# A change to a kernel

A Trainium2 kernel in Tile. Each change is traced through the code before it is run; then its result is given, and at the end why.

## The inputs

From the reference program:

~~~python
D_MODEL = 1024
BATCH = 1
SEQ = 1024
DEPTH = 1
DEC_BATCH = 8
DEC_SEQ = 1
PAST_LEN = 512
PAGE_SIZE = 128
HEAD_DIM = 64
N_HEADS_A = (D_MODEL // 2) // HEAD_DIM
D_A = N_HEADS_A * HEAD_DIM
D_B = D_MODEL // 4
D_C = D_MODEL // 4
D_MIX = D_A + D_B + D_C
D_IN = 3 * D_A + 2 * D_B + D_C
DILATED = ((128, 1), (512, 4), (2048, 16))
WINDOW_MAX = 2048
BLK = 128
CONV_WIDTH = 31
POOL_WINDOWS = (2, 4, 8, 16)
POOL_GROUP = D_C // len(POOL_WINDOWS)
POOL_PREFIX = max(POOL_WINDOWS) - 1
NUM_BUCKETS = 32
MAX_EXACT = NUM_BUCKETS // 2
REL_MAX_DIST = WINDOW_MAX
D_FF = ((8 * D_MODEL // 3 + 255) // 256) * 256
EPS = 1e-6
NEG_INF = -1e30
kernel_name = 'hybrid_dilated_conv_pool_decoder_step'
_drawn_inputs = setup_inputs
def setup_inputs(seed: int = 0) -> dict:
    key = jax.random.key(seed)
    ks = jax.random.split(key, 32)
    f32 = jnp.float32
    def nrm(k, shape, scale):
        return jax.random.normal(k, shape, f32) * scale
    w_buf = min(WINDOW_MAX, PAST_LEN)
    return {
        'x_prompt': nrm(ks[0], (BATCH, SEQ, D_MODEL), 1.0),
        'x_sample': nrm(ks[1], (DEC_BATCH, DEC_SEQ, D_MODEL), 1.0),
        'cache_attn_k': nrm(ks[2], (DEPTH, DEC_BATCH, w_buf, N_HEADS_A, HEAD_DIM), 1.0),
        'cache_attn_v': nrm(ks[3], (DEPTH, DEC_BATCH, w_buf, N_HEADS_A, HEAD_DIM), 1.0),
        'cache_conv': nrm(ks[4], (DEPTH, DEC_BATCH, CONV_WIDTH - 1, D_B), 0.5),
        'cache_pool': nrm(ks[5], (DEPTH, DEC_BATCH, POOL_PREFIX, D_C), 1.0),
        'rel_bias': nrm(ks[6], (NUM_BUCKETS, N_HEADS_A), 0.5),
        'g_ffn1': 1.0 + nrm(ks[7], (DEPTH, D_MODEL), 0.05),
        'w_ffn1_gu': nrm(ks[8], (DEPTH, D_MODEL, 2 * D_FF), D_MODEL ** -0.5),
        'w_ffn1_down': nrm(ks[9], (DEPTH, D_FF, D_MODEL), D_FF ** -0.5),
        'g_mix': 1.0 + nrm(ks[10], (DEPTH, D_MODEL), 0.05),
        'w_in': nrm(ks[11], (DEPTH, D_MODEL, D_IN), D_MODEL ** -0.5),
        'g_q': 1.0 + nrm(ks[12], (DEPTH, HEAD_DIM), 0.05),
        'g_k': 1.0 + nrm(ks[13], (DEPTH, HEAD_DIM), 0.05),
        'conv_w': nrm(ks[14], (DEPTH, CONV_WIDTH, D_B), CONV_WIDTH ** -0.5),
        'conv_b': nrm(ks[15], (DEPTH, D_B), 0.02),
        'conv_ln_g': 1.0 + nrm(ks[16], (DEPTH, D_B), 0.05),
        'conv_ln_b': nrm(ks[17], (DEPTH, D_B), 0.02),
        'conv_pw': nrm(ks[18], (DEPTH, D_B, D_B), D_B ** -0.5),
        'pool_w': nrm(ks[19], (DEPTH, len(POOL_WINDOWS), POOL_GROUP, POOL_GROUP), POOL_GROUP ** -0.5),
        'pool_scale': 1.0 + nrm(ks[20], (DEPTH, D_C), 0.1),
        'w_out': nrm(ks[21], (DEPTH, D_MIX, D_MODEL), D_MIX ** -0.5),
        'g_ffn2': 1.0 + nrm(ks[22], (DEPTH, D_MODEL), 0.05),
        'w_ffn2_gu': nrm(ks[23], (DEPTH, D_MODEL, 2 * D_FF), D_MODEL ** -0.5),
        'w_ffn2_down': nrm(ks[24], (DEPTH, D_FF, D_MODEL), D_FF ** -0.5),
    }
def setup_inputs(seed=0):
    import zlib
    import numpy as np
    out = dict(_drawn_inputs(seed))
    spreads = {}
    factors = {'g_q': 8.0, 'conv_b': 5.749, 'conv_ln_g': 3.266, 'conv_ln_b': 8.0, 'g_ffn2': 3.114}
    for name, (base, spread) in spreads.items():
        noise = np.random.default_rng([zlib.crc32(name.encode()), seed]).standard_normal(out[name].shape)
        drawn = base * np.exp(spread * noise) if base else spread * noise
        out[name] = __import__('jax').numpy.asarray(drawn.astype(out[name].dtype))
    for name, factor in factors.items():
        out[name] = (out[name] * factor).astype(out[name].dtype)
    return out
~~~

## The kernel

This version passes the check below. Parts that the changes do not touch are left out, as marked.

~~~python
import math
import numpy as np
import concourse.bass as bass
import concourse.tile as tile
from concourse import mybir
F32 = mybir.dt.float32
F32R = mybir.dt.float32r
AF = mybir.ActivationFunctionType
ALU = mybir.AluOpType
PSUM = bass.MemoryType.PSUM
DRAM = bass.MemoryType.DRAM
P = 128
D = 1024
KT = D // P
SEQ = 1024
NS = 8
T = SEQ + NS
CW = T // 3
CH = [slice(i * CW, (i + 1) * CW) for i in range(3)]
FF = 2816
NF = FF // P
PAST = 512
EPS = 1e-6
NEG = -1e30
NEAR = list(range(PAST - 128, PAST))
FAR = list(range(0, PAST - 128, 4))
# ... lines 27 to 33 stand in the diff
                  / np.float32(math.log(128)) * np.float32(16)).astype(np.int32)
    return np.where(d < 16, d, np.minimum(large, 31))
def _count(d):
    return ((d >= 0) & (d <= 128)) * 1 + ((d >= 0) & (d <= 512) & (d % 4 == 0)) + ((d >= 0) & (d % 16 == 0))
def _rows(d):
    d = np.asarray(d)
    m = np.zeros((33, d.size), np.float32)
    c = _count(d)
    ok = d >= 0
    m[_bucket(np.maximum(d, 0))[ok], np.arange(d.size)[ok]] = 1.0
    m[32] = np.where(c > 0, np.log(np.maximum(c, 1)), NEG).astype(np.float32)
    return m
def _constants():
    out = {}
    e = np.zeros((P, 3, P), np.float32)
    e[:, 0] = np.eye(P)
# ... lines 50 to 56 stand in the diff
        s[64:, t, 2 * t + 1] = 1.0 / 64
        b[[2 * t, 32 + 2 * t], t, :64] = 1.0
        b[[2 * t + 1, 33 + 2 * t], t, 64:] = 1.0
    out["c_sel"] = s
    out["c_bc"] = b
    out["c_rel"] = np.concatenate([_rows(1023 - np.arange(1152)), _rows(np.arange(1152) - 127)], axis=1)
    out["c_srel"] = _rows(PAST - np.array(NEAR + FAR + [PAST]))
    hm = np.zeros((P, 528), np.float32)
# ... lines 65 to 107 left out
    put("gq", np.tile(a["g_q"][0], 2)[:, None])
# ... lines 109 to 132 left out
class Trunk:
    def __init__(self, tc, io):
        self.tc, self.nc, self.io = tc, tc.nc, io
    def run(self):
        tc = self.tc
        with tc.tile_pool(name="cst", bufs=1) as self.cst, \
                tc.tile_pool(name="pgs", bufs=NPG) as self.pgs, \
                tc.tile_pool(name="wr", bufs=NWR) as self.wrp, \
                tc.tile_pool(name="wh", bufs=NWH) as self.whp, \
                tc.tile_pool(name="tmp", bufs=NTMP) as self.tmp, \
                tc.tile_pool(name="dr", bufs=1, space=DRAM) as self.dr, \
                tc.tile_pool(name="ps", bufs=8, space=PSUM) as self.psp:
            self.body()
    def pg(self, name, dt=F32):
        return self.pgs.tile([P, PG], dt, tag="pg", name=name)
    def wpage(self, name, dt=F32):
        return self.whp.tile([P, D], dt, tag="wh", name=name)
    def t(self, name, w=CW, dt=F32):
        return self.tmp.tile([P, w], dt, tag="t", name=name)
    def ps(self):
        return self.psp.tile([P, 512], F32, tag="ps", name="ps")
    def hi(self, out, src):
        self.nc.scalar.activation(out, src, AF.Copy)
    def lo(self, out, src, hi, eng=None):
        (eng or self.nc.vector).tensor_tensor(out, src, hi.bitcast(F32), op=ALU.subtract)
    def unit(self, src, eng=None, n=D):
        nc = self.nc
        raw = self.wrp.tile([P, D], F32, tag="wr", name="wr")
        nc.sync.dma_start(raw[:, :n], src)
        hi = self.whp.tile([P, D], F32R, tag="wh", name="whi")
        lo = self.whp.tile([P, D], F32R, tag="wh", name="wlo")
# ... lines 164 to 169 stand in the diff
        for i, (wh, wl, xh, xl) in enumerate(pairs):
            mm(out, wh, xh, start=i == 0, stop=False)
            mm(out, wh, xl, start=False, stop=False)
            mm(out, wl, xh, start=False, stop=i == n - 1)
    def v(self, name, i=0):
        k = VEC[name] + i
        return self.vec[:, k:k + 1]
    def scaled(self, h, g, k, c):
        nc = self.nc
        src = h[k][:, CH[c]]
        xh, xl = self.xh[k][:, CH[c]], self.xl[k][:, CH[c]]
        nc.scalar.activation(xh, src, AF.Copy, scale=self.v(g, k))
        nc.vector.scalar_tensor_tensor(xl, src, self.v(g, k), xh.bitcast(F32), op0=ALU.mult, op1=ALU.subtract)
    def square(self, h, k, c, direct=False):
# ... lines 184 to 190 stand in the diff
            sq = nxt
        self.part[c] = sq
        acc = self.acc
        def total():
            if k < n:
                acc[c] = self.ps()[:, :CW]
            nc.tensor.matmul(acc[c], self.mat[:, 1, :], sq, start=k < n, stop=k == KT - 1)
            if k == KT - 1:
                sd = self.t("sd")
                nc.scalar.activation(sd, acc[c], AF.Sqrt, bias=self.eps)
                nc.vector.reciprocal(self.r[:, CH[c]], sd)
        if k % n == n - 1:
            self.late.append(total)
            if direct:
                self.flush()
    def new_x(self):
        self.xh = [self.pg("xh", F32R) for _ in range(KT)]
        self.xl = [self.pg("xl", F32R) for _ in range(KT)]
        self.acc = [None] * 3
        self.part = [None] * 3
    def proj(self, w, c, out):
        hi, lo = w
# ... lines 213 to 219 stand in the diff
        groups, f = [], 0
        for size in [1] + [2] * 9 + [3]:
            groups.append(list(range(f, f + size)))
            f += size
        def load_gu(f):
            if f < NF:
                gu_w[f] = [self.unit(wgu[f, s]) for s in range(2)]
        def gu(f):
            w = gu_w.pop(f)
            if f == 0:
                for k in range(KT):
# ... lines 231 to 233 left out
            mh, ml = self.pg("mh", F32R), self.pg("ml", F32R)
            for c in range(3):
                pg, pu = self.ps(), self.ps()
                self.proj(w[0], c, pg[:, :CW])
                self.proj(w[1], c, pu[:, :CW])
                if f == 0:
                    self.flush()
                    if c < 2:
                        for k in range(KT):
# ... lines 243 to 246 left out
                r = self.r[:, CH[c]]
                nc.vector.tensor_tensor(sg, pg[:, :CW], r, op=ALU.mult)
                nc.scalar.activation(sg, sg, AF.Silu)
                nc.vector.tensor_tensor(m, pu[:, :CW], sg, op=ALU.mult)
                nc.gpsimd.tensor_tensor(m, m, r, op=ALU.mult)
# ... lines 252 to 257 stand in the diff
            if last:
                order = [(d, c) for c in range(3) for d in range(KT)]
            for d, c in order:
                ps = self.ps()[:, :CW]
                col = slice(d * P, (d + 1) * P)
                self.mm3(ps, [(dn_w[f][0][:, col], dn_w[f][1][:, col], hm[f][0][:, CH[c]], hm[f][1][:, CH[c]])
                              for f in fs])
                nc.vector.scalar_tensor_tensor(h[d][:, CH[c]], ps, 0.5, h[d][:, CH[c]], op0=ALU.mult, op1=ALU.add)
                if last:
                    if d == 4:
                        self.flush()
                    done(d, c)
# ... lines 270 to 273 left out
        for fs in groups:
            for i, f in enumerate(fs):
                load_gu(f + 1)
                if f == fs[-1]:
                    for e in fs:
                        dn_w[e] = self.unit(wdn[e])
# ... lines 280 to 282 left out
            prev = fs
        if n == 1:
            self.new_x()
        down(prev)
    def load_x(self, h, cs):
# ... lines 288 to 293 stand in the diff
            f()
    def body(self):
        nc, io, cst = self.nc, self.io, self.cst
        self.late = []
        self.h = h = [self.pg(f"h{k}") for k in range(KT)]
        self.mat = cst.tile([P, 3, P], F32, name="mat")
        nv = io["vec"].shape[1]
# ... lines 301 to 315 stand in the diff
        mh, ml, h = self.mixer(hd)
        w = self.unit(io["wout"][0])
        for d in range(KT):
            hi, lo = w
            if d + 1 < KT:
                w = self.unit(io["wout"][d + 1])
            for c in range(3):
                ps = self.ps()[:, :CW]
                self.mm3(ps, [(hi[:, k * P:(k + 1) * P], lo[:, k * P:(k + 1) * P], mh[k][:, CH[c]], ml[k][:, CH[c]])
                              for k in range(KT)])
                nc.vector.tensor_tensor(h[d][:, CH[c]], ps, h[d][:, CH[c]], op=ALU.add)
                self.square(h, d, c)
        self.new_x()
        self.ffn(h, 2, "g2",
                 lambda d, c: nc.sync.dma_start(io["yT"][d * P:(d + 1) * P, CH[c]], h[d][:, CH[c]]))
# ... lines 331 to 337 stand in the diff
            v = misc[0:rows, at[0]:at[0] + n]
            at[0] += n
            if len(shape) == 2:
                v = v.rearrange("p (a b) -> p a b", b=shape[1])
            return v
# ... lines 343 to 354 stand in the diff
        vr = part(P, 9)
        extp = self.wpage("extp")
        ext = []
        for t in range(2):
            e = extp[:, t * 248:(t + 1) * 248].rearrange("p (a b) -> p a b", b=31)
# ... lines 360 to 362 left out
            ext.append((e, pe))
        glu = []
        for t in range(2):
            wg, wv = w
            w = [unit(15), unit(13)] if t == 0 else [unit(16)]
            g = self.pg(f"glu{t}")
            nc.gpsimd.memset(g[:, 0:30], 0.0)
            for c in range(3):
                pg, pv = self.ps()[:, :CW], self.ps()[:, :CW]
# ... lines 372 to 382 left out
            glu.append(g)
        conv = self.conv_taps(glu, [e[0] for e in ext])
        pooled = []
        for t in range(2):
            wc = w[0]
            w = [unit((17, 0)[t])]
            x = self.pg(f"cx{t}")
            nc.gpsimd.memset(x[:, 0:16], 0.0)
            for c in range(3):
                ps = self.ps()[:, :CW]
                self.proj(wc, c, ps)
                nc.vector.tensor_tensor(x[:, 16 + c * CW:16 + (c + 1) * CW], ps, self.r[:, CH[c]], op=ALU.mult)
                next(conv, None)
                next(conv, None)
            nc.gpsimd.tensor_copy(ext[t][1][:, :, 15], x[:, 16 + SEQ:16 + T])
# ... lines 398 to 428 stand in the diff
                self.proj(wq, c, ps)
                self.flush()
# ... lines 431 to 450 stand in the diff
                for k in range(KT):
                    s = slice((k % 4) * 256, (k % 4 + 1) * 256)
                    wh, wl = ws[k // 4]
                    mm(ps, self.xh[k][:, tok], wh[:, s], start=k == 0, stop=False)
                    mm(ps, self.xh[k][:, tok], wl[:, s], start=False, stop=False)
                    mm(ps, self.xl[k][:, tok], wh[:, s], start=False, stop=k == KT - 1)
                self.flush()
                if hf == 0:
                    pr = self.ps()
                    mm(pr[:, 0:1], self.r[0:1, tok], self.mat[0:1, 0, 0:1], start=True, stop=True)
                    nc.scalar.activation(vr[:, i:i + 1], pr[:, 0:1], AF.Copy)
                if i < 8:
                    nc.scalar.activation(vt[i // 2][:, i % 2, col], ps, AF.Copy, scale=vr[:, i:i + 1])
                else:
                    nc.scalar.activation(vs[96:128, col], ps[96:128], AF.Copy, scale=vr[96:128, i:i + 1])
                next(side, None)
        for _ in side:
            pass
# ... lines 469 to 525 stand in the diff
        n = 16 + SEQ
        s = [x]
        cur = x
        for w in (1, 2, 4, 8)[:2 + 2 * t]:
            nxt = self.pg("win")
            g.memset(nxt[:, 0:16], 0.0)
            g.tensor_tensor(nxt[:, 16:n], cur[:, 16:n], cur[:, 16 - w:n - w], op=ALU.add)
            s.append(nxt)
            cur = nxt
        out = self.pg("pooled")
        for q in range(2):
            w = WINDOWS[2 * t + q]
            src = s[2 * t + q + 1]
            sl = slice(q * 64, (q + 1) * 64)
            nc.vector.tensor_tensor(src[sl, 16:32], src[sl, 16:32], poolc[sl, t, 1:17], op=ALU.mult)
# ... lines 541 to 547 left out
    def conv_taps(self, glu, ext):
        nc = self.nc
        self.cy = []
        for t in range(2):
# ... lines 552 to 559 left out
            nc.vector.tensor_reduce(red[:, 0:8], pv, op=ALU.add, axis=mybir.AxisListType.X)
            nc.vector.tensor_scalar(y[:, SEQ:T], red[:, 0:8], self.v("cb", t), None, op0=ALU.add)
            for j in range(31):
                src = glu[t][:, j:j + SEQ]
                if j == 0:
                    nc.vector.tensor_scalar(y[:, 0:SEQ], src, self.v("cw", 31 * t), self.v("cb", t),
                                            op0=ALU.mult, op1=ALU.add)
                else:
                    nc.vector.scalar_tensor_tensor(y[:, 0:SEQ], src, self.v("cw", 31 * t + j), y[:, 0:SEQ],
                                                   op0=ALU.mult, op1=ALU.add)
# ... lines 570 to 576 stand in the diff
            ps = self.ps()[:, :CW]
            for t in range(2):
                nc.tensor.matmul(ps, ones, y[t][:, CH[c]], start=t == 0, stop=t == 1)
            sq = []
            for t in range(2):
                nc.vector.tensor_tensor(y[t][:, CH[c]], y[t][:, CH[c]], ps, op=ALU.subtract)
                s = self.t("sq")
                nc.scalar.activation(s, y[t][:, CH[c]], AF.Square)
                sq.append(s)
            yield
            ps = self.ps()[:, :CW]
            for t in range(2):
                nc.tensor.matmul(ps, ones, sq[t], start=t == 0, stop=t == 1)
            sd, r = self.t("sd"), self.t("r")
            nc.scalar.activation(sd, ps, AF.Sqrt, bias=self.eps)
# ... lines 592 to 597 left out
        for c in range(3):
            for t in range(2):
                yy = y[t][:, CH[c]]
                nc.scalar.activation(yy, yy, AF.Silu, bias=self.v("lb", t))
                zh, zl = self.t("zh", dt=F32R), self.t("zl", dt=F32R)
                self.hi(zh, yy)
                self.lo(zl, yy, zh, nc.gpsimd)
                z.append((zh, zl))
            yield
            for m in range(2):
                ps = self.ps()[:, :CW]
                self.mm3(ps, [(wsm[0][:, k * 256 + m * P:k * 256 + (m + 1) * P],
                               wsm[1][:, k * 256 + m * P:k * 256 + (m + 1) * P],
                               z[2 * c + k][0], z[2 * c + k][1]) for k in range(2)])
# ... lines 612 to 618 stand in the diff
                dh, dl = self.t("dh", dt=F32R), self.t("dl", dt=F32R)
                self.hi(dh, pooled[t][:, CH[c]])
                self.lo(dl, pooled[t][:, CH[c]], dh, nc.gpsimd)
                z.append((dh, dl))
            yield
            for t in range(2):
                ps = self.ps()[:, :CW]
# ... lines 626 to 632 stand in the diff
        hm = self.pg("hm")
# ... lines 634 to 654 stand in the diff
            yield
        pr = self.pg("pr")
        st = self.t("st")
        prv = pr[:, 0:2 * NKEY].rearrange("p (r j) -> p r j", j=NKEY)
        for r in range(2):
            nc.vector.tensor_scalar(prv[:, r, :], S[r], -1.0, None, op0=ALU.mult)
        nc.vector.tensor_reduce(st[:, 0:2], prv, op=ALU.min, axis=mybir.AxisListType.X)
# ... lines 662 to 684 stand in the diff
                nc.sync.dma_start(vv[nf - 1:nf, 1, :], vs[120 + b:121 + b, :])
                for i, n in enumerate((P, nf)):
# ... lines 687 to 707 stand in the diff
            q, k = qk[p], qk[4 + p]
# ... lines 709 to 715 stand in the diff
                nc.sync.dma_start(k2[e][o, 0:SEQ].bitcast(F32), k2[e][a, 0:SEQ].bitcast(F32))
                self.lo(kl[a, 0:SEQ], k[a, 0:SEQ], k2[e][a, 0:SEQ], nc.gpsimd)
# ... lines 718 to 849 stand in the diff
    arrays = _layout(inputs)
    nc = bacc.Bacc("TRN2", target_bir_lowering=False, num_devices=1)
    io = {n: nc.dram_tensor(n, a.shape, mybir.dt.from_np(a.dtype), kind="ExternalInput").ap()
          for n, a in arrays.items()}
    for n, s in OUTS.items():
        io[n] = nc.dram_tensor(n, s, F32, kind="ExternalOutput").ap()
# ... lines 856 to 858 left out
    y, k, v = r["yT"].T, r["kT"].T, r["vN"]
    heads = (8, 64)
    return tuple(np.ascontiguousarray(m) for m in (
        y[:SEQ].reshape(1, SEQ, D), y[SEQ:].reshape(NS, 1, D),
        k[:SEQ].reshape(1, 1, SEQ, *heads), v[:SEQ].reshape(1, 1, SEQ, *heads),
        r["convp"].T.reshape(1, 1, 30, 256), r["poolp"].T.reshape(1, 1, 15, 256),
        k[SEQ:].reshape(1, NS, 1, *heads), v[SEQ:].reshape(1, NS, 1, *heads),
        r["convs"].transpose(1, 2, 0)[None], r["pools"].transpose(1, 2, 0)[None]))
~~~

## The check

Each version is built for the chip and then run in the instruction-level simulator with its race detector on. The run must end, and the outputs must be finite and agree with the reference within bounds. A version can fail by a data race, a semaphore race, a deadlock, NaN or inf, wrong values, a read of memory that it has not written, or a refusal by the build. The simulator fills memory that was never written with NaN and refuses most reads of bytes that still belong to an earlier tile. Tile gives a tile its slot at its first write; tiles of one tag take their slots in the order in which the code first writes them, while other ready work may be reordered; a deadlock over slots is found when the kernel is built. The race detector takes semaphore waits and drains, with what follows from them, as order. Queue order serves between TensorE's matmuls and transposes, except in the row-tile case below; on another engine it does not order a compute instruction's write after an earlier compute instruction's read, whatever the distance. It also counts as data races, when nothing orders them, two engines on one PSUM bank and 32-partition quadrant, reads included; two matmuls from different row tiles of one tiling mode into one bank and quadrant; and two Pool instructions in which different Q7 cores both read or both write the same 16 partitions, the cores being counted from each operand's start partition. A wait on an engine's compute instruction covers its earlier compute instructions. Most reads of SBUF or PSUM bytes last written under another tensor's name are refused, padding included.

## Change 1, to the kernel above

~~~diff
--- before.py
+++ after.py
@@ -27,7 +27,7 @@
 NKEY = len(NEAR) + len(FAR) + 1
 WINDOWS = (2, 4, 8, 16)
 PG = 1064
-NPG, NWR, NWH, NTMP = 30, 2, 12, 11
+NPG, NWR, NWH, NTMP = 32, 2, 10, 10
 def _bucket(d):
     d = np.asarray(d)
     large = 16 + (np.log(np.maximum(d, 1).astype(np.float32) / np.float32(16))
@@ -50,7 +50,7 @@
     e[:, 1] = 1.0 / D
     e[:, 2] = 1.0 / 256
     out["c_mat"] = e
-    s = np.zeros((P, 8, 16), np.float32)
+    s = np.zeros((P, 8, P), np.float32)
     b = np.zeros((48, 8, P), np.float32)
     for t in range(8):
         s[:64, t, 2 * t] = 1.0 / 64
@@ -164,6 +164,15 @@
         self.hi(hi[:, :n], raw[:, :n])
         self.lo(lo[:, :n], raw[:, :n], hi[:, :n], eng)
         return hi, lo
+    def small_unit(self, src, n):
+        nc = self.nc
+        raw = self.wrp.tile([P, D], F32, tag="wr", name="wr")
+        nc.sync.dma_start(raw[:, :n], src)
+        both = self.wpage("wboth", F32R)
+        hi, lo = both[:, 0:n], both[:, n:2 * n]
+        self.hi(hi, raw[:, :n])
+        self.lo(lo, raw[:, :n], hi, nc.gpsimd)
+        return hi, lo
     def mm3(self, out, pairs):
         mm = self.nc.tensor.matmul
         n = len(pairs)
@@ -184,7 +193,7 @@
         nc = self.nc
         sq = self.t("sq")
         nc.scalar.activation(sq, h[k][:, CH[c]], AF.Square)
-        n = 1 if direct else KT // 2
+        n = 1 if direct else KT
         if k % n:
             nxt = self.t("sacc")
             nc.gpsimd.tensor_tensor(nxt, self.part[c], sq, op=ALU.add)
@@ -213,7 +222,7 @@
         xh, xl = self.xh, self.xl
         self.mm3(out, [(hi[:, k * P:(k + 1) * P], lo[:, k * P:(k + 1) * P], xh[k][:, CH[c]], xl[k][:, CH[c]])
                        for k in range(KT)])
-    def ffn(self, h, n, g, done):
+    def ffn(self, h, n, g, done, side=iter(())):
         nc = self.nc
         wgu, wdn = self.io[f"wgu{n}"], self.io[f"wdn{n}"]
         gu_w, dn_w, hm = {}, {}, {}
@@ -252,6 +261,9 @@
                 self.hi(mh[:, CH[c]], m)
                 self.lo(ml[:, CH[c]], m, mh[:, CH[c]])
             hm[f] = (mh, ml)
+            if f >= 2:
+                for _ in range(2):
+                    next(side, None)
         def down(fs):
             last = fs[-1] == NF - 1
             order = [(d, c) for d in range(KT) for c in range(3)]
@@ -288,6 +300,24 @@
         for c in cs:
             for k in range(KT):
                 self.nc.sync.dma_start(h[k][:, CH[c]], self.io["x"][c, :, k])
+    def toeplitz(self):
+        nc, io = self.nc, self.io
+        rd = self.dr.tile([8, 2304], F32, name="rd")
+        for c0 in range(0, 2304, 256):
+            onehot, rows, ps = self.t("onehot"), self.t("rows"), self.ps()[0:8, 0:256]
+            nc.sync.dma_start(onehot[0:33, 0:256], io["c_rel"][:, c0:c0 + 256])
+            yield
+            nc.tensor.matmul(ps, self.rel[:, 0:8], onehot[0:33, 0:256], start=True, stop=True)
+            nc.scalar.activation(rows[0:8, 0:256], ps, AF.Copy)
+            nc.sync.dma_start(rd[:, c0:c0 + 256], rows[0:8, 0:256])
+            yield
+        self.zd = []
+        for i in range(16):
+            z = self.dr.tile([P, 1168], F32, name=f"zd{i}")
+            nc.sync.dma_start(bass.AP(z.tensor, z.offset, [[1153, P], [1, 1151]]),
+                              bass.AP(rd.tensor, rd.offset + (i // 2) * 2304 + (i % 2) * 1152, [[0, P], [1, 1151]]))
+            self.zd.append(z)
+            yield
     def flush(self):
         late, self.late = self.late, []
         for f in late:
@@ -301,15 +331,17 @@
         self.vec = cst.tile([P, nv], F32, name="vec")
         self.eps = cst.tile([P, 1], F32, name="eps")
         self.r = cst.tile([P, T], F32, name="r")
+        self.rel = cst.tile([33, 136], F32, name="rel")
         nc.vector.memset(self.eps, EPS)
         nc.gpsimd.dma_start(self.vec, io["vec"])
         nc.gpsimd.dma_start(self.mat, io["c_mat"])
+        nc.gpsimd.dma_start(self.rel, io["rel"])
         self.load_x(h, (0,))
         self.new_x()
         def done1(d, c):
             self.scaled(h, "gm", d, c)
             self.square(h, d, c)
-        self.ffn(h, 1, "g1", done1)
+        self.ffn(h, 1, "g1", done1, self.toeplitz())
         hd = self.dr.tile([KT, P, T], F32, name="hd")
         for k in range(KT):
             nc.sync.dma_start(hd[k], h[k][:, :T])
@@ -331,7 +363,7 @@
     def mixer(self, hd):
         nc, io, cst = self.nc, self.io, self.cst
         win = io["win"]
-        misc = cst.tile([P, 344], F32, name="misc")
+        misc = cst.tile([P, 272], F32, name="misc")
         at = [0]
         def part(rows, *shape):
             n = int(np.prod(shape))
@@ -343,12 +375,9 @@
         def unit(m):
             return self.unit(win[m], nc.gpsimd)
         w = [unit(14), unit(12)]
-        sel = part(P, 8, 16)
-        nc.sync.dma_start(sel, io["c_sel"])
         poolc = part(P, 2, 17)
         nc.sync.dma_start(poolc, io["c_pool"])
-        rel = part(33, 136)
-        nc.sync.dma_start(rel, io["rel"])
+        smq = part(P, 8, 8)
         gq = part(P, 1)
         nc.vector.tensor_scalar(gq, self.v("gq"), 0.125, None, op0=ALU.mult)
         smp = part(P, 4, 8)
@@ -398,31 +427,20 @@
             nc.sync.dma_start(io["poolp"][t * P:(t + 1) * P], x[:, 16 + SEQ - 15:16 + SEQ])
             nc.sync.dma_start(io["pools"][t * P:(t + 1) * P], ext[t][1][:, :, 1:16])
             pooled.append(self.pool_windows(t, x, ext[t][1], poolc))
-        rd = self.dr.tile([8, 2304], F32, name="rd")
-        for i in range(3):
-            onehot, rows = self.pg("onehot"), self.pg("rows")
-            nc.sync.dma_start(onehot[0:33, 0:768], io["c_rel"][:, i * 768:(i + 1) * 768])
-            for j in range(2):
-                ps = self.ps()[0:8, 0:384]
-                nc.tensor.matmul(ps, rel[:, 0:8], onehot[0:33, j * 384:(j + 1) * 384], start=True, stop=True)
-                nc.scalar.activation(rows[0:8, j * 384:(j + 1) * 384], ps, AF.Copy)
-            nc.sync.dma_start(rd[:, i * 768:(i + 1) * 768], rows[0:8, 0:768])
-        zd = []
-        for i in range(16):
-            z = self.dr.tile([P, 1168], F32, name=f"zd{i}")
-            nc.sync.dma_start(bass.AP(z.tensor, z.offset, [[1153, P], [1, 1151]]),
-                              bass.AP(rd.tensor, rd.offset + (i // 2) * 2304 + (i % 2) * 1152, [[0, P], [1, 1151]]))
-            zd.append(z)
-        acc = [self.ps()[0:16, :CW] for _ in range(3)]
+        sraw, sel = self.wpage("sraw"), self.wpage("sel", F32R)
+        nc.sync.dma_start(sraw, io["c_sel"].rearrange("p a b -> p (a b)"))
+        nc.scalar.activation(sel, sraw, AF.Copy)
+        acc = [self.ps()[:, :CW] for _ in range(3)]
         order = [0, 4, 1, 5, 2, 6, 3, 7]
         qk = [None] * 8
         wv = None
+        pool = self.pool_tail(pooled)
         for n, t in enumerate(order):
             wq = w[0]
             if n < 7:
                 w = [unit(order[n + 1])]
             else:
-                wv = [self.unit(io["wv"][0, kh], nc.gpsimd) for kh in range(2)]
+                wv = [self.unit(io["wv"][0, kh]) for kh in range(2)]
             x = self.pg(f"qk{t}")
             for c in range(3):
                 ps = self.ps()[:, :CW]
@@ -431,20 +449,39 @@
                 nc.vector.tensor_tensor(x[:, CH[c]], ps, self.r[:, CH[c]], op=ALU.mult)
                 sq = self.t("sq")
                 nc.scalar.activation(sq, x[:, CH[c]], AF.Square)
-                self.late.append(lambda c=c, t=t, n=n, sq=sq: nc.tensor.matmul(
-                    acc[c], sel[:, t, :], sq, start=n == 0, stop=n == 7))
+                sh, sl = self.t("sh", dt=F32R), self.t("sl", dt=F32R)
+                self.hi(sh, sq)
+                self.lo(sl, sq, sh, nc.gpsimd)
+                def total(c=c, t=t, n=n, sh=sh, sl=sl):
+                    col = sel[:, t * P:(t + 1) * P]
+                    nc.tensor.matmul(acc[c], col, sh, start=n == 0, stop=False)
+                    nc.tensor.matmul(acc[c], col, sl, start=False, stop=n == 7)
+                self.late.append(total)
+                if n > 3:
+                    next(pool, None)
                 next(conv, None)
                 next(conv, None)
             qk[t] = x
         mm = nc.tensor.matmul
         vt = [self.whp.tile([P, 2, 512], F32, tag="wh", name=f"v{i}") for i in range(4)]
-        vs = self.wpage("vs")[:, 0:512]
-        side = self.side_v(conv, qk, acc, sel, gq, pooled)
+        vs = self.pg("vs")[:, 0:512]
+        mh, ml, ah, al, h = [], [], [], [], []
+        def tail():
+            for x in self.conv_out + pooled:
+                xh, xl = self.pg("mixh", F32R), self.pg("mixl", F32R)
+                mh.append(xh)
+                ml.append(xl)
+                for c in range(3):
+                    self.hi(xh[:, CH[c]], x[:, CH[c]])
+                    self.lo(xl[:, CH[c]], x[:, CH[c]], xh[:, CH[c]], nc.gpsimd)
+                    yield
+        rest = self.attention(qk, vt, smp, ah, al, self.sample_attention(smq, vs, smp), tail())
+        side = self.side_v(conv, qk, acc, gq, smq)
         for hf in range(2):
             col = slice(hf * 256, (hf + 1) * 256)
             ws = wv
             if hf == 0:
-                wv = [self.unit(io["wv"][1, kh], nc.gpsimd) for kh in range(2)]
+                wv = [self.unit(io["wv"][1, kh]) for kh in range(2)]
             for i in range(9):
                 tok = slice(i * P, (i + 1) * P) if i < 8 else slice(T - P, T)
                 ps = self.ps()[:, 0:256]
@@ -469,57 +506,51 @@
         for i in range(8):
             nc.sync.dma_start(io["vN"][i * P:(i + 1) * P], vt[i // 2][:, i % 2, :])
         nc.sync.dma_start(io["vN"][SEQ:T], vs[120:128])
-        mh, ml = [], []
-        h = []
-        def tail():
-            for x in self.conv_out + pooled:
-                xh, xl = self.pg("mixh", F32R), self.pg("mixl", F32R)
-                mh.append(xh)
-                ml.append(xl)
-                for c in range(3):
-                    self.hi(xh[:, CH[c]], x[:, CH[c]])
-                    self.lo(xl[:, CH[c]], x[:, CH[c]], xh[:, CH[c]], nc.gpsimd)
-                yield
-        ah, al = [], []
-        self.attention(qk, vt, zd, smp, ah, al, self.sample_attention(qk, vs, rel, smp), tail())
+        rest()
         for k in range(KT):
             h.append(self.pg(f"h{k}"))
             nc.sync.dma_start(h[k][:, :T], hd[k])
         return ah + mh, al + ml, h
-    def side_v(self, conv, qk, acc, sel, gq, pooled):
+    def side_v(self, conv, qk, acc, gq, smq):
         nc, io = self.nc, self.io
         for _ in conv:
             pass
-        bcx, bcr = self.wpage("bcx", F32R), self.wpage("bcr")
-        nc.sync.dma_start(bcr[0:48, 0:D], io["c_bc"].rearrange("p a b -> p (a b)"))
-        nc.scalar.activation(bcx[0:48, 0:D], bcr[0:48, 0:D], AF.Copy)
-        stat = self.pg("stat")
+        bcx = self.pg("bcx", F32R)
+        for i in range(4):
+            bcr = self.t("bcr")
+            nc.sync.dma_start(bcr[0:48, 0:256], io["c_bc"][:, 2 * i:2 * i + 2].rearrange("p a b -> p (a b)"))
+            nc.scalar.activation(bcx[0:48, i * 256:(i + 1) * 256], bcr[0:48, 0:256], AF.Copy)
         rr = self.pg("rr", F32R)
         nc.gpsimd.memset(rr.bitcast(F32), 0.0)
         yield
         for c in range(3):
-            sc = stat[0:16, CH[c]]
-            nc.scalar.activation(sc, acc[c], AF.Sqrt, bias=self.eps[0:16])
+            sc = self.t("stat")[0:16]
+            nc.scalar.activation(sc, acc[c][0:16], AF.Sqrt, bias=self.eps[0:16])
             nc.vector.reciprocal(sc, sc)
             self.hi(rr[0:16, CH[c]], sc)
             self.lo(rr[32:48, CH[c]], sc, rr[0:16, CH[c]])
         tail = self.conv_tail()
-        for _ in range(7):
-            next(tail, None)
-            yield
-        for t in (4, 0, 5, 1, 6, 2, 7, 3):
+        def norm(t):
             for c in range(3):
                 ps = self.ps()[:, :CW]
                 nc.tensor.matmul(ps, bcx[0:48, t * P:(t + 1) * P], rr[0:48, CH[c]], start=True, stop=True)
                 nc.vector.scalar_tensor_tensor(qk[t][:, CH[c]], qk[t][:, CH[c]], gq if t < 4 else self.v("gk"), ps,
                                                op0=ALU.mult, op1=ALU.mult)
+            nc.gpsimd.tensor_copy(smq[:, t, :], qk[t][:, SEQ:T])
             if t >= 4:
                 nc.sync.dma_start(io["kT"][(t - 4) * P:(t - 3) * P], qk[t][:, 0:T])
+        next(tail, None)
+        yield
+        norm(4)
+        norm(0)
+        next(tail, None)
+        yield
+        for t in (5, 1, 6, 2, 7, 3):
+            norm(t)
             next(tail, None)
             yield
         for _ in tail:
             yield
-        yield from self.pool_tail(pooled)
     def pool_windows(self, t, x, pe, poolc):
         nc = self.nc
         g = nc.gpsimd
@@ -570,7 +601,7 @@
                 yield
     def conv_tail(self):
         nc, io = self.nc, self.io
-        wsm = self.unit(io["wsm"][:, 0:512], nc.gpsimd, 512)
+        wsm = self.small_unit(io["wsm"][:, 0:512], 512)
         y = self.conv_out = self.cy
         ones = self.mat[:, 2, :]
         for c in range(3):
@@ -612,7 +643,7 @@
                 nc.scalar.activation(y[m][:, CH[c]], ps, AF.Copy)
     def pool_tail(self, pooled):
         nc, io = self.nc, self.io
-        w = self.unit(io["wsm"][:, 512:768], nc.gpsimd, 256)
+        w = self.small_unit(io["wsm"][:, 512:768], 256)
         for c in range(3):
             z = []
             for t in range(2):
@@ -626,7 +657,7 @@
                 col = slice(t * P, (t + 1) * P)
                 self.mm3(ps, [(w[0][:, col], w[1][:, col], z[t][0], z[t][1])])
                 nc.scalar.activation(pooled[t][:, CH[c]], ps, AF.Copy, scale=self.v("ps", t))
-    def sample_attention(self, qk, vs, rel, smp):
+    def sample_attention(self, smq, vs, smp):
         nc, io = self.nc, self.io
         mm = nc.tensor.matmul
         nf = NKEY - P
@@ -634,21 +665,23 @@
         nc.sync.dma_start(hm[:, 0:528], io["c_hm"])
         srel = self.t("srel")
         nc.sync.dma_start(srel[0:33, 0:NKEY], io["c_srel"])
-        S = [self.ps()[:, 0:NKEY] for _ in range(2)]
-        for r in range(2):
-            mm(S[r], rel[:, 8:136], srel[0:33, 0:NKEY], start=True, stop=False)
         qs = self.pg("qs")
         nc.gpsimd.memset(qs[:, 0:1024], 0.0)
         for p in range(4):
             for e in range(2):
                 sl = slice(e * 64, (e + 1) * 64)
                 q0 = p * 256 + 2 * p + e
-                nc.vector.tensor_copy(qs[sl, q0:q0 + 225:32], qk[p][sl, SEQ:T])
+                nc.gpsimd.tensor_copy(qs[sl, q0:q0 + 225:32], smq[sl, p, :])
+        yield
+        S = [self.ps()[:, 0:NKEY] for _ in range(2)]
+        for p in range(4):
             for r in range(2):
-                kt = self.pg("kt")
+                if p == 0:
+                    mm(S[r], self.rel[:, 8:136], srel[0:33, 0:NKEY], start=True, stop=False)
+                kt = self.wpage("kt")
                 kv = kt[:, 0:4 * NKEY].rearrange("p (b j) -> p b j", j=NKEY)
                 nc.sync.dma_start(kv[:, :, 0:NKEY - 1], io["ckt"][p, :, r * 4:(r + 1) * 4])
-                nc.vector.tensor_copy(kv[:, :, NKEY - 1], qk[4 + p][:, SEQ + r * 4:SEQ + r * 4 + 4])
+                nc.gpsimd.tensor_copy(kv[:, :, NKEY - 1], smq[:, 4 + p, r * 4:r * 4 + 4])
                 for g in range(4):
                     q0 = p * 256 + (4 * r + g) * 32
                     mm(S[r][32 * g:32 * g + 32, :], qs[:, q0:q0 + 32], kv[:, g, :], start=False, stop=p == 3)
@@ -662,23 +695,27 @@
         for r in range(2):
             nc.scalar.activation(prv[:, r, :], prv[:, r, :], AF.Exp, bias=st[:, r:r + 1], scale=-1.0,
                                  accum_out=st[:, 2 + r:3 + r])
+        yield
         nc.vector.reciprocal(st[:, 4:6], st[:, 2:4])
-        yield
-        ptm = self.pg("ptm")
+        dgs = []
         for r in range(2):
             dg = self.t("dg")
             nc.vector.tensor_scalar(dg[:, 0:P], self.mat[:, 0, :], st[:, 4 + r:5 + r], None, op0=ALU.mult)
+            dgs.append(dg)
+        yield
+        ptm = pr[:, 2 * NKEY:2 * NKEY + 512]
+        for r in range(2):
             for i, (k0, n) in enumerate(((0, P), (P, nf))):
                 ps = self.ps()[0:n, 0:P]
-                mm(ps, prv[:, r, k0:k0 + n], dg[:, 0:P], start=True, stop=True)
+                mm(ps, prv[:, r, k0:k0 + n], dgs[r][:, 0:P], start=True, stop=True)
                 nc.vector.tensor_copy(ptm[0:n, (2 * r + i) * P:(2 * r + i + 1) * P], ps)
+        yield
         om = self.pg("om")
         for r in range(2):
-            yield
             O = self.ps()
             for g in range(4):
-                vb = self.pg("vb")
-                vv = vb[:, 0:1024].rearrange("p (i f) -> p i f", i=2)
+                vb = self.wpage("vb")
+                vv = vb.rearrange("p (i f) -> p i f", i=2)
                 b = 4 * r + g
                 nc.sync.dma_start(vv[:, 0, :], io["cv"][b, 0:P])
                 nc.sync.dma_start(vv[0:nf - 1, 1, :], io["cv"][b, P:NKEY - 1])
@@ -687,21 +724,22 @@
                     c0 = (2 * r + i) * P + 32 * g
                     mm(O[32 * g:32 * g + 32, :], ptm[0:n, c0:c0 + 32], vv[0:n, i, :], start=i == 0, stop=i == 1)
             nc.vector.tensor_tensor(om[:, r * 512:(r + 1) * 512], O, hm[:, 0:512], op=ALU.mult)
-        yield
+            yield
         for p in range(4):
             ps = self.ps()[:, 0:8]
             for r in range(2):
                 mm(ps, om[:, r * 512 + p * P:r * 512 + (p + 1) * P], hm[:, 512 + 8 * r:520 + 8 * r],
                    start=r == 0, stop=r == 1)
             nc.scalar.activation(smp[:, p, :], ps, AF.Copy)
-    def attention(self, qk, vt, zd, smp, mh, ml, sample, tail):
-        nc = self.nc
+    def attention(self, qk, vt, smp, mh, ml, sample, tail):
+        nc, zd = self.nc, self.zd
         ident = self.mat[:, 0, :]
         mm = nc.tensor.matmul
         ones = self.cst.tile([P, P], F32R, name="ones")
         one = self.t("one")
         nc.gpsimd.memset(one[:, 0:P], 1.0)
         nc.scalar.activation(ones, one[:, 0:P], AF.Copy)
+        mr = []
         half = [slice(0, 64), slice(64, 128)]
         pair = {}
         def prep(p):
@@ -709,7 +747,14 @@
             qs = [self.pg("qs", F32R) for _ in range(2)]
             k2 = [self.pg("k2", F32R) for _ in range(2)]
             kl = self.pg("kl", F32R)
-            bt = []
+            st = self.tmp.tile([P, 2, 32], F32, tag="sm", bufs=3, name="st")
+            pair[p] = (qs, k2, kl, [], [], st)
+            for s in range(2):
+                for e in range(2):
+                    b = self.wpage("bias")
+                    z = zd[2 * (2 * p + e) + s]
+                    nc.sync.dma_start(b, bass.AP(z.tensor, z.offset + 127, [[1152, P], [1, D]]))
+                    pair[p][3 + s].append(b)
             for e in range(2):
                 a, o = half[e], half[1 - e]
                 self.hi(k2[e][a, 0:SEQ], k[a, 0:SEQ])
@@ -718,132 +763,122 @@
                 yield
                 self.hi(qs[e][a, 0:SEQ], q[a, 0:SEQ])
                 self.lo(qs[e][o, 0:SEQ], q[a, 0:SEQ], qs[e][a, 0:SEQ], nc.gpsimd)
-                for s in range(2):
-                    b = self.wpage("bias")
-                    z = zd[2 * (2 * p + e) + s]
-                    nc.sync.dma_start(b, bass.AP(z.tensor, z.offset + 127, [[1152, P], [1, D]]))
-                    bt.append(b)
                 yield
-            st = self.tmp.tile([P, 64], F32, tag="sm", bufs=3, name="st")
-            pair[p] = (qs, k2, kl, bt, st)
         def stats(p):
-            qs, k2, kl, bt, st = pair[p]
+            qs, k2, kl, bt, _, st = pair[p]
             for i in range(8):
                 n = (i + 1) * P
                 qc = slice(i * P, (i + 1) * P)
+                pts = [self.pg("pt") for _ in range(2)]
+                for h, c0 in enumerate(range(0, n, 512)):
+                    w = min(512, n - c0)
+                    kc = slice(c0, c0 + max(w, 256))
+                    y0 = 896 - i * P + c0
+                    for e in range(2):
+                        a = half[e]
+                        S = self.ps()[:, 0:max(w, 256)]
+                        mm(S, qs[e][:, qc], k2[e][:, kc], start=True, stop=False)
+                        mm(S, qs[e][a, qc], kl[a, kc], start=False, stop=True)
+                        nc.vector.tensor_tensor_reduce(pts[e][:, c0:c0 + w], S[:, 0:w], bt[e][:, y0:y0 + w],
+                                                       scale=-1.0, scalar=3e38, op0=ALU.add, op1=ALU.min,
+                                                       accum_out=st[:, e, i + 8 * h:i + 8 * h + 1])
+                    if c0 + w < n:
+                        yield
+                if n > 512:
+                    nc.vector.tensor_tensor(st[:, :, i], st[:, :, i], st[:, :, i + 8], op=ALU.min)
                 for e in range(2):
-                    a = half[e]
-                    o = e * 32 + i
-                    pt = self.pg("pt")
-                    for h, c0 in enumerate(range(0, n, 512)):
-                        w = min(512, n - c0)
-                        S = self.ps()
-                        kc = slice(c0, c0 + max(w, 256))
-                        mm(S[:, 0:max(w, 256)], qs[e][:, qc], k2[e][:, kc], start=True, stop=False)
-                        mm(S[:, 0:max(w, 256)], qs[e][a, qc], kl[a, kc], start=False, stop=True)
-                        y0 = 896 - i * P + c0
-                        nc.vector.tensor_tensor_reduce(pt[:, c0:c0 + w], S[:, 0:w], bt[2 * e][:, y0:y0 + w],
-                                                       scale=-1.0, scalar=3e38, op0=ALU.add, op1=ALU.min,
-                                                       accum_out=st[:, o + 8 * h:o + 8 * h + 1])
-                    if n > 512:
-                        nc.vector.tensor_tensor(st[:, o:o + 1], st[:, o:o + 1], st[:, o + 8:o + 9], op=ALU.min)
-                    nc.scalar.activation(pt[:, 0:n], pt[:, 0:n], AF.Exp, bias=st[:, o:o + 1], scale=-1.0,
-                                         accum_out=st[:, o + 16:o + 17])
+                    nc.scalar.activation(pts[e][:, 0:n], pts[e][:, 0:n], AF.Exp, bias=st[:, e, i:i + 1], scale=-1.0,
+                                         accum_out=st[:, e, i + 16:i + 17])
                 yield
-            sv = st.rearrange("p (e x) -> p e x", x=32)
             nm = self.tmp.tile([P, 2, 8], F32, tag="nm", bufs=2, name="nm")
-            nc.scalar.activation(nm, sv[:, :, 16:24], AF.Ln)
-            nc.vector.tensor_tensor(nm, sv[:, :, 0:8], nm, op=ALU.subtract)
+            nc.scalar.activation(nm, st[:, :, 16:24], AF.Ln)
+            nc.vector.tensor_tensor(nm, st[:, :, 0:8], nm, op=ALU.subtract)
             yield
             ps = self.ps()[0:16, 0:P]
             mm(ps, nm.rearrange("p e i -> p (e i)"), ident, start=True, stop=True)
             mt = [self.tmp.tile([16, P], F32R, tag="mt", bufs=2, name="mt") for _ in range(2)]
             self.hi(mt[0], ps)
             self.lo(mt[1], ps, mt[0])
-            mr = self.pg("mr", F32R)
             for e in range(2):
                 for s in range(2):
-                    r = 64 * e + s
-                    nc.sync.dma_start(mr[r:r + 1, 0:SEQ].bitcast(F32), mt[s][8 * e:8 * e + 8, :].bitcast(F32))
-            pair[p] += (mr,)
+                    r = 64 * e + 32 * (p % 2) + s
+                    nc.sync.dma_start(mr[0][r:r + 1, 0:SEQ].bitcast(F32), mt[s][8 * e:8 * e + 8, :].bitcast(F32))
         pending = []
         def values(p):
-            qs, k2, kl, bt, st, mr = pair.pop(p)
-            O = []
-            def combine(j, pts):
+            qs, k2, kl, _, bt, st = pair.pop(p)
+            O = {}
+            def combine(j, h, q0, q1, pT):
                 if j == 0:
-                    O.extend([self.ps(), self.ps()])
-                for h in range(2):
-                    q1 = 512 * (h + 1)
-                    q0 = max(j * P, 512 * h)
-                    for e in range(2):
-                        hc = (2 * p + e) * 64
-                        if q0 < q1:
-                            mm(O[h][half[e], q0 - 512 * h:512], vt[j // 2][:, j % 2, hc:hc + 64], pts[e][:, q0:q1],
-                               start=j == 0, stop=j == 4 * h + 3)
-                if j == 3:
-                    xh, xl = self.pg("mixh", F32R), self.pg("mixl", F32R)
-                    self.hi(xh[:, SEQ:T], smp[:, p, :])
-                    self.lo(xl[:, SEQ:T], smp[:, p, :], xh[:, SEQ:T])
-                    mh.append(xh)
-                    ml.append(xl)
-                if j % 4 == 3:
-                    h = j // 4
+                    O[h] = self.ps()
+                for e in range(2):
+                    hc = (2 * p + e) * 64
+                    mm(O[h][half[e], q0 - 512 * h:512], vt[j // 2][:, j % 2, hc:hc + 64], pT[:, e, 0:q1 - q0],
+                       start=j == 0, stop=j == 4 * h + 3)
+                if j == 3 and h == 0:
+                    mh.append(self.pg("mixh", F32R))
+                    ml.append(self.pg("mixl", F32R))
+                if j == 4 * h + 3:
                     col = slice(512 * h, 512 * (h + 1))
                     self.hi(mh[p][:, col], O[h])
                     self.lo(ml[p][:, col], O[h], mh[p][:, col])
             for j in range(8):
                 kc = slice(j * P, (j + 1) * P)
-                pts = [self.pg("pT") for _ in range(2)]
-                for h in range(2):
+                for h in range(j // 4, 2):
                     q1 = 512 * (h + 1)
                     q0 = max(j * P, 512 * h)
-                    if q0 >= q1:
-                        continue
                     s0 = min(q0, q1 - 256)
+                    w = q1 - q0
+                    pT = self.pg("pT")[:, 0:1024].rearrange("p (e q) -> p e q", e=2)
                     for e in range(2):
                         a = half[e]
+                        m0 = 64 * e + 32 * (p % 2)
                         S = self.ps()[:, 0:q1 - s0]
                         mm(S, k2[e][:, kc], qs[e][:, s0:q1], start=True, stop=False)
                         mm(S, kl[a, kc], qs[e][a, s0:q1], start=False, stop=False)
-                        mm(S, ones[64 * e:64 * e + 2, :], mr[64 * e:64 * e + 2, s0:q1], start=False, stop=True)
-                        nc.vector.tensor_tensor(pts[e][:, q0:q1], S[:, q0 - s0:q1 - s0],
-                                                bt[2 * e + 1][:, q0 - j * P:q1 - j * P], op=ALU.add)
-                        nc.scalar.activation(pts[e][:, q0:q1], pts[e][:, q0:q1], AF.Exp)
-                while pending:
-                    pending.pop(0)()
-                pending.append(lambda j=j, pts=pts: combine(j, pts))
-                yield
-        for _ in prep(0):
-            pass
-        nxt = prep(1)
-        for _ in stats(0):
-            next(nxt, None)
-            next(sample, None)
-        for _ in nxt:
-            pass
-        plan = [2, 2, 1, 1, 1, 1, 2, 1]
-        for p in range(4):
-            st = stats(p + 1) if p < 3 else iter(())
-            nxt = prep(p + 2) if p < 2 else iter(())
-            for j, _ in enumerate(values(p)):
-                for _ in range(plan[j]):
-                    next(st, None)
-                if j % 2:
+                        mm(S, ones[m0:m0 + 2, :], mr[0][m0:m0 + 2, s0:q1], start=False, stop=True)
+                        nc.vector.tensor_tensor(pT[:, e, 0:w], S[:, q0 - s0:q1 - s0],
+                                                bt[e][:, q0 - j * P:q1 - j * P], op=ALU.add)
+                    nc.scalar.activation(pT[:, :, 0:w], pT[:, :, 0:w], AF.Exp)
+                    if len(pending) > 1:
+                        pending.pop(0)()
+                    pending.append(lambda j=j, h=h, q0=q0, q1=q1, pT=pT: combine(j, h, q0, q1, pT))
+                    yield
+        def rest():
+            mr.append(self.pg("mr", F32R))
+            for _ in prep(0):
+                next(sample, None)
+            nxt = prep(1)
+            for k, _ in enumerate(stats(0)):
+                next(sample, None)
+                if k % 2:
                     next(nxt, None)
-                if p < 2:
-                    next(sample, None)
-                if p == 3 and j % 2:
-                    next(tail, None)
-            for g in (nxt, st):
-                for _ in g:
-                    pass
-        for _ in sample:
-            pass
-        for _ in tail:
-            pass
-        while pending:
-            pending.pop(0)()
+            for _ in nxt:
+                pass
+            for p in range(4):
+                st = stats(p + 1) if p < 3 else iter(())
+                nxt = prep(p + 2) if p < 2 else iter(())
+                for k, _ in enumerate(values(p)):
+                    for _ in range(2 if k < 3 else 1):
+                        next(st, None)
+                    if k >= 8:
+                        next(nxt, None)
+                    if p == 0:
+                        next(sample, None)
+                    if p == 3:
+                        next(tail, None)
+                for g in (nxt, st):
+                    for _ in g:
+                        pass
+            while pending:
+                pending.pop(0)()
+            for _ in sample:
+                pass
+            for _ in tail:
+                pass
+            for p in range(4):
+                self.hi(mh[p][:, SEQ:T], smp[:, p, :])
+                self.lo(ml[p][:, SEQ:T], smp[:, p, :], mh[p][:, SEQ:T])
+        return rest
 def kernel(**inputs):
     import concourse.bacc as bacc
     from concourse.bass_utils import run_bass_kernel_spmd
~~~

### Trace

1. The hunks, in order.
- Pools: `pg` 30→32 slots, `wh` 12→10, `t` 11→10.
- `c_sel` widens from `(P,8,16)` to `(P,8,P)`.
- `small_unit`: hi and lo in one `wh` page.
- `square`: `n = KT`, one accumulation chain per chunk.
- `ffn` gains `side`; `toeplitz` becomes a generator (tags `t`, `ps`; DRAM `rd`, `zd`).
- `self.rel` moves to `cst`; `misc` shrinks to 272 and gains `smq`.
- Mixer: `sel` becomes an F32R `wh` page, `acc` is `[:, :CW]`, `sh`/`sl` are new, `pool_tail` runs in the qk loop.
- `vs` moves to `pg`; the `attention` prologue is traced before `side_v`.
- `side_v`: `bcx` in `pg`, `bcr` and `stat` in `t`, `norm` fills `smq`.
- `sample_attention`: reads `smq`; `kt`, `vb` become `wh` pages; `ptm` sits inside `pr`.
- `attention`: four `bias` pages per `prep`, e-loop innermost, one shared `mr`, new `rest()` schedule.

2. SBUF. A `pg` page is 1064×4 = 4256 B, a `wh` page 4096 B, a `t` tile 344×4 = 1376 B. Change: +8512 −8192 −1376 = −1056 B; `rel` adds 544 B, `misc` drops 288 B. Net −800 B, so space does not grow.

3. `toeplitz` count. 9 column blocks × 2 yields + 16 = 34 yields. `gu` gives two `next` for f = 2..21, which is 40. All 16 `zd` exist before `attention` takes `self.zd`. Each `ps` is named before a `yield` but first written after it, at the matmul, and read at once by the `Copy`.

4. `square` with `n = 8`. `total` is queued only at k = 7: `k < n` holds, so it allocates `acc[c]` and runs with `start=True, stop=True`. k = 0 sets `part`, k = 1..7 add. In the `wout` loop three `part` tiles live, plus `sq` and `sacc`: 5 of 10.

5. qk loop, `wh` slots. At n = 4: `wq` 2, next `w` 2, `sel` 1, `wboth` 1; `sraw` is freed after one copy. At n = 7: `wq` 2, `wv` 4, `sel` 1 = 7. `pool_tail` takes four `next` calls, (n=4, c=0..2) and (n=5, c=0), and finishes there. `sel` columns 16..127 are zero, so `acc` is written on 128 partitions and `acc[c][0:16]` is read.

6. V loop, `wh` slots. hf = 0: `ws` 4, prefetched `wv` 4, `sel` until the `flush` at i = 0: 9, then 8. Then `v0` at i = 0, `wsm` in the second `next(side)` (i = 1), `v1` at i = 2, `v2` at i = 4, `v3` at i = 6. Readers that free a page: `ws` is read by the matmuls of every i up to 8; the prefetched `wv` only in hf = 1; `vt` in `rest()`. Live count: 8 + `v0` = 9, + `wsm` = 10 at i = 1. `v1` at i = 2 would be the eleventh.

7. Can a slot come free by reordering? `v1`'s writer is the ScalarE `activation(vt[1][:, 0, col], ps, ...)`, holding the PSUM tile of i = 2. Tile may run other ready work ahead. Candidates are `wsm` or the four `ws` pages.
- `ws` frees after the matmuls of i = 8. Each i below 8 needs a `ps` bank, released only by the copy into `vt[i // 2]`. With `v1` blocked, `v2` and `v3` are blocked too, by tag order. Tag `ps` has 8 banks. `acc`'s three are released at i = 1 by the `Sqrt`. Tiles i = 2..7 pin six banks, i = 8 needs a seventh, and the `pr` and `norm`/`conv_tail` tiles rotate through the rest. With seven pinned at most, one bank remains.
- Each rotating tile must be releasable without `v1`. `pr` is freed by the `vr` copy, `norm`'s `ps` by its `scalar_tensor_tensor` on `qk[t]`, `conv_tail`'s by `y` updates. None touches `wh`. `vs` is a `pg` page now.
So the matmuls of i = 3..8 can run ahead, free `ws`, and `v1`..`v3` take three of those four slots. `wsm` also frees once `conv_tail` ends. The tag orders give no cycle here: tight, but it resolves. The old code had 8 + 4 `vt` + `vs` + `bcx` + `bcr` + 2 `wsm` against 12, an excess of the same kind, which agrees with this reading.

8. `rest()`, `wh` slots. Four `vt` pages live until the last `combine`. `prep(0)` now writes four `bias` pages before its first `yield`: 8. The `kt` pages rotate in the remaining two. `prep(0)` has 4 yields: sample runs its prologue, p = 0, 1, 2 (the `yield` at the end of the p body). `stats(0)` at k = 0 gives p = 3. At k = 1 `prep(1)` writes four more `bias` pages, order s=0 e0, e1, s=1 e0, e1. Live: `vt` 4, pair 0 s=1 pages 2 (read in `values(0)`), pair 0 s=0 pages 2 (read through i = 7 of `stats(0)`). Two free slots take pair 1's s=0 pages; the s=1 pages need `stats(0)` to finish: then 4+2+4 = 10, full.

9. The `vb` pages come next in tag order. Sample steps in `stats(0)`: k=1 softmax, k=2 `dgs`, k=3 `ptm`, k=4 r=0 with four `vb`, k=5 r=1. `vb` follows pair 1's four pages, so it needs an eleventh slot. Holders: `vt` (end), pair 0 s=1 (last read in `values(0)` j = 7), pair 1 s=0 (`stats(1)` i = 7), pair 1 s=1 (`values(1)`). A `vb` slot therefore needs all of `values(0)`'s score loop or all of `stats(1)`, both traced later.

10. Can those run ahead of the `vb` work? The first write of `O = self.ps()` is `mm(O[32 * g:32 * g + 32, :], ptm[...], vv[0:n, i, :], ...)`, which reads `vv`, so it waits for `vb`. `O` has tag `ps` and is written at k = 4 of `stats(0)`. Every later `S = self.ps()` in `stats(0)` (k ≥ 5), `values(0)` and `stats(1)` is first written after `O` by tag order. The cycle: `vb` waits on pair 1's s=1 `bias` writes; these wait on pair 0's s=0 pages; those are read by `tensor_tensor_reduce` at i = 7, whose `S` comes after `O`; `O` waits on `vb`. Slots at that point: `vt` 4 + pair 0 4 + pair 1 s=0 2 = 10, none releasable. The old code loaded `vb` into `pg`. An error of one or two yields in the sample count does not matter: `stats(0)` has 13 yields, `prep(1)` starts at k = 1, and `vb` falls between that and i = 7.

11. Remaining places, briefly. `mr` rows 0,1,32,33,64,65,96,97 alternate by `p % 2`, and each is written by `stats(p)` before `values(p)` reads it. `ptm` spans 450..962 of 1064. `misc`: 34+64+1+32+9 = 140 in the printed lines; other lines of `mixer` are left out. `pts` are complete over `0:n` before the `Exp`. The `ones[m0:m0 + 2]` operand starts at 0/32/64/96, into a bank shared with other row tiles; that would show only in a run.

12. Ranking. The `wh`/`ps` cycle of steps 8–10 follows from slot counts and tag order on every schedule, and a slot deadlock is found at build, ahead of any race or value fault. An operand refusal while tracing is possible but not shown. The forecast is a deadlock.

Verdict before the run: it deadlocks (chance of passing: 9 in 100).

### Result

The version deadlocked.

~~~text
DeadlockException: Deadlock detected!
Tile wr_11022 (needed by I-11023, InstDMACopy from kernel.py::161) is waiting for a slot of tag 'wr' (without tag= or offset=, a tile's tag is its name) of pool 'wr' (bufs=2); all of that tag's slots are held by wr_10926, wr_10932.
Tile bias_9462 (needed by I-9463, InstDMACopy from kernel.py::756) is waiting for a slot of tag 'wh' of pool 'wh' (bufs=10); all of that tag's slots are held by bias_9329, bias_9331, bias_9333, bias_9335, bias_9458, bias_9460, v0_8542, v1_8543, v2_8544, v3_8545.
If the tiles on a line above must be live at the same time, raise bufs= for their tag or give some of them another tag.
  line 891, in kernel: with tile.TileContext(nc) as tc:
~~~

## Trying a fix

Steps 8 to 10 found it: `bias_9462` is pair 1's third page; `bias_9329` to `bias_9335`, `bias_9458`, `bias_9460` and `v0` to `v3` hold all ten `wh` slots. A repair must put every `vb` ahead of `prep(1)`; delaying `prep(1)` costs no slot.

~~~diff
--- before.py
+++ after.py
@@ -851,5 +851,5 @@
             for k, _ in enumerate(stats(0)):
                 next(sample, None)
-                if k % 2:
+                if k > 4 and k % 2:
                     next(nxt, None)
             for _ in nxt:
~~~

At k = 5 `sample` traces its last `vb` before `prep(1)` starts, so `vb` rotates in the two slots beside four `vt` and four `bias` pages. `prep(1)` takes its four steps at 5, 7, 9 and 11. The later `bias` pages wait only on reads traced before their own readers. Tag `pg` peaks near 31 of 32. The build never reached the race detector, and the Pool copies into `qs[sl]` from partition 64 could show a second fault. Chance of passing: 60 in 100.

The patched version passed the check.

The run confirms that the cycle is gone and that no second fault shows; it does not test the chip, where the patched version was not run. The patch cures the fault and gives up the overlap of `prep(1)` with k = 1 and 3 of `stats(0)`. The sentence "A repair must put every `vb` ahead of `prep(1)`" is too strong: `vb = self.pg("vb")` with `vb[:, 0:1024]` in the `rearrange`, as before the change, would by the code also cut the cycle (not run).

## Why change 1 failed

The check supplies the rule: tiles of one tag are first written in code order, and a slot deadlock is found at build. A tile queued behind a waiting one waits too, even if it is needed to free the slots.

The original kernel also loaded four `bias` pages per `prep`, but had 12 `wh` slots, and `kt` and `vb` in `pg`, so no `ps` tile of `sample_attention` waited for a `wh` slot.

On a chip. The build stops while the instructions are being ordered, so no program exists and nothing reaches a chip.

The trace in hindsight. Steps 8 to 10 decided it, and they hold: the ten holders that step 10 counts are those in the message. The links through `vb` and `O` are not named there; they recount from the code (4 yields in `prep`, 13 in `stats`, `vb` at k = 4 and 5). By the code, the message's `wr` line is a consequence: line 161 is the load in `unit`, whose raw page is freed only once the `hi` and `lo` pages of tag `wh` are written, and those queue behind `bias_9462`.

Step 7 rested on reordering and on partly left-out `conv_tail` lines; `v1`..`v3` holding slots in the message shows that the V loop resolves. Its reason that `conv_tail`'s banks are freed by `y` updates is false for one of them: the bank of the squares is read by the `Sqrt` into `sd`. That does not touch `wh` either. Step 11 left the `misc` total open on left-out lines. The patched version keeps `misc`, `mr` and `ones[m0:m0 + 2, :]` unchanged, so the build accepts them and the simulator reports no row-tile race.

To carry over. When a change shrinks a tag's `bufs`, moves tiles into it or reorders their first writes, count the long-lived holders at each prefetch. If a first write must wait, check whether a later tile of that tag is needed by the releasing reader, directly or through the first write of another tag's tile (here `ps`) that must come before a tile of that reader.
